# A change to a kernel

A Trainium2 kernel in raw Bass. Each change is traced through the code before it is run; then its result is given, and at the end why.

## The inputs

From the reference program:

~~~python
D_MODEL = 1024
BATCH = 1
SEQ = 1024
DEPTH = 1
DEC_BATCH = 8
DEC_SEQ = 1
PAST_LEN = 1024
PAGE_SIZE = 128
N_ADA = 6
EPS = 1e-6
NEG_INF = -1e30
ROPE_THETA = 500000.0
MLA_HEADS = 8
Q_LORA = 256
KV_LORA = 128
QK_NOPE = 64
QK_ROPE = 32
QK_DIM = QK_NOPE + QK_ROPE
V_HEAD = 64
LAT_DIM = KV_LORA + QK_ROPE
Q_BLOCK = 128
DIL_GROUPS = ((128, 1), (512, 4), (2048, 16))
N_DIL_GROUPS = 3
DIL_HEADS = 4
DIL_HEAD_DIM = 128
ROT_DIM = DIL_HEAD_DIM // 4
PEER_HEADS = 8
N_KEYS = 128
N_EXPERTS = N_KEYS * N_KEYS
PK_DIM = 256
PK_HALF = PK_DIM // 2
PEER_TOPK = 16
PEER_BLOCK = 256
O_KVL = Q_LORA
O_KR = O_KVL + KV_LORA
O_DIL = O_KR + QK_ROPE
O_GATE = O_DIL + 3 * N_DIL_GROUPS * DIL_HEADS * DIL_HEAD_DIM
IN_COLS = O_GATE + 2 * D_MODEL
MLA_OUT = MLA_HEADS * V_HEAD
DIL_OUT = DIL_HEADS * DIL_HEAD_DIM
kernel_name = 'hybrid_mla_dilated_peer_step'
~~~

The reference program's inputs, by name, type and shape:

~~~text
x_prompt: float32 [1, 1024, 1024]
x_sample: float32 [8, 1, 1024]
c_prompt: float32 [1, 1024]
c_sample: float32 [8, 1024]
cache_latent: float32 [1, 80, 128, 160]
state_dil0: float32 [1, 8, 128, 2, 4, 128]
state_dil1: float32 [1, 8, 512, 2, 4, 128]
state_dil2: float32 [1, 8, 1024, 2, 4, 128]
page_table: int32 [8, 8]
norm_mix_g: float32 [1, 1024]
norm_ffn_g: float32 [1, 1024]
w_ada: float32 [1, 1024, 6144]
b_ada: float32 [1, 6144]
w_in: float32 [1, 1024, 7072]
g_q_lora: float32 [1, 256]
g_kv_lora: float32 [1, 128]
w_uq: float32 [1, 256, 8, 96]
w_uk: float32 [1, 128, 8, 64]
w_uv: float32 [1, 128, 8, 64]
g_mla_qn: float32 [1, 96]
g_mla_kn: float32 [1, 96]
g_dil_qn: float32 [1, 128]
g_dil_kn: float32 [1, 128]
w_branch_mla: float32 [1, 512, 1024]
w_branch_dil: float32 [1, 512, 1024]
w_out: float32 [1, 1024, 1024]
w_pq: float32 [1, 1024, 2048]
sub_keys: float32 [1, 8, 2, 128, 128]
expert_u: float32 [1, 16384, 1024]
expert_v: float32 [1, 16384, 1024]
~~~

## The kernel

This version passes the check below. Parts that the changes do not touch are left out, as marked.

~~~python
from contextlib import ExitStack
import concourse.bass as bass
import math
import numpy as np
from concourse import mybir
F32 = mybir.dt.float32
F32R = mybir.dt.float32r
I32 = mybir.dt.int32
U32 = mybir.dt.uint32
BF16 = mybir.dt.bfloat16
ACT = mybir.ActivationFunctionType
ALU = mybir.AluOpType
AX = mybir.AxisListType
P = 128
D = 1024
KD = D // P
NPR = 1024
NSA = 8
# ... lines 19 to 22 left out
TILES = [(t * P, P) for t in range(NPR // P)] + [(NPR, NSA)]
EPS = 1e-6
NEG = -1e30
# ... lines 26 to 31 left out
NG, DH, DE = 3, 4, 128
GW = DH * DE
RH = 16
PAGE, NPAGE, PAST = 128, 8, 1024
PH, NK, TOPK = 8, 128, 16
EARLY, MIX_BATCHES = 2, 30
# ... lines 38 to 43 left out
class Steps:
# ... lines 45 to 52 left out
    def loop(self, i, per, first=0):
        self.base, self.per = self.n, per
        self.off = (i - first) * per if first else i * per
# ... lines 56 to 70 left out
def sub_slice(g, b, row0=0):
    first, step = sub_tokens(g, b)
    return slice(first - row0, first - row0 + step * (P - 1) + 1, step)
# ... lines 74 to 83 left out
def setup(nc, c, ctx, IN, OUT):
    def sem(name):
        return ctx.enter_context(nc.semaphore(name))
    def sb(name, shape, dt=F32):
        return ctx.enter_context(nc.sbuf_tensor(name, shape, dt))
    c.nc, c.IN, c.OUT = nc, IN, OUT
    c.psum = ctx.enter_context(nc.psum_tensor("banks", [P, 8, 512], F32))
    c.ps = [c.psum[:, i] for i in range(8)]
    c.vstep = Steps(sem("vector_step"))
# ... lines 93 to 98 left out
    c.dram = {}
    def scratch(name, shape):
        c.dram[name] = nc.dram_tensor(name, shape, F32, kind="Internal").ap()
    scratch("x1_dram", (P, KD, TOK))
    scratch("q_dil_sample", (NG, NSA * GW))
# ... lines 104 to 109 stand in the diff
    return [ctx.enter_context(c.nc.sbuf_tensor(name, shape, F32, side="right")) for name, shape in tensors.items()]
def same_place(c, ctx, shape, tensors, **side):
    found = []
    for name, dt in tensors[:-1]:
        with c.nc.sbuf_tensor(name, shape, dt, **side) as t:
            found.append(t)
    return found + [ctx.enter_context(c.nc.sbuf_tensor(tensors[-1][0], shape, tensors[-1][1], **side))]
# ... lines 117 to 128 left out
def add_bias(dve, c, first, products):
    tiles = slice(first * KD, (first + 2) * KD)
# ... lines 131 to 137 left out
def stage_ada_and_norm(c):
# ... lines 139 to 141 left out
    with ExitStack() as ctx:
# ... lines 143 to 145 left out
        sc, bT = c.silu_c, c.b_adaT
# ... lines 147 to 160 left out
        with nc.Block() as block:
# ... lines 162 to 200 left out
            def _(dve):
# ... lines 202 to 204 left out
                dve.tensor_tensor(sc[:], sig[:], cT[:], ALU.mult).then_inc(silu, 1)
# ... lines 206 to 227 left out
            def _(pe):
# ... lines 229 to 236 left out
                for n in range(NOW):
                    pe.wait_ge(w_in[n % SL], 16 * (n // SL + 1))
                    for k in range(KD):
                        ins = pe.matmul(out[:, n * (1 + NSA):(n + 1) * (1 + NSA)], w[n % SL][:, k, :],
                                        sc[:, k, :], start=(k == 0), stop=(k == KD - 1))
# ... lines 242 to 268 left out
def stage_mla_project(c):
    nc, IN, OUT = c.nc, c.IN, c.OUT
    HB = MH // 2
    NT = len(TILES)
    with ExitStack() as ctx:
# ... lines 274 to 292 left out
        A, B, KV, TR, KN, V, X0, X1 = c.ps
# ... lines 294 to 301 left out
        with nc.Block() as block:
            @block.sync
            def _(sp):
# ... lines 305 to 308 left out
                for i in range(4):
                    sp.wait_ge(lat_out[i], 16 * ((NT + 3 - i) // 4))
# ... lines 311 to 465 left out
            def _(dve):
# ... lines 467 to 516 left out
                dve.wait_ge(s["lat"], NT)
                dve.tensor_copy(c.lat_s[:], lat[(NT - 1) % 4][0:NSA, :])
def stage_attention(c, name, heads, width, QT, KT, V, span, finish, normed):
    nc = c.nc
    NT = NPR // P
# ... lines 522 to 530 left out
    with ExitStack() as ctx:
# ... lines 532 to 536 left out
        s = {t: c.sem(f"{name}_{t}") for t in "mm nmax exp turn copy pv out tile".split()}
        S = [c.ps[0:2], c.ps[2:4]]
# ... lines 539 to 560 left out
        with nc.Block() as block:
# ... lines 562 to 622 left out
            def _(dve):
                def maxima(u):
# ... lines 625 to 630 left out
                    at = (m0 % 4) * P
# ... lines 632 to 710 left out
def stage_mla_sample(c):
    nc, IN = c.nc, c.IN
    R = MH * NSA
# ... lines 714 to 716 left out
    M = P // 4
    with ExitStack() as ctx:
# ... lines 719 to 734 left out
        sc = sb("scores", [R, PAST + NSA])
# ... lines 736 to 741 left out
        s = {t: c.sem("ms_" + t) for t in ("prep qw kr tr trc kn sq red sc root inv invt invc new nmax "
                                           "exp norm pt ptc ctx ctxr ctxt ctxc out zero").split()}
        pages_in = [c.sem(f"ms_pages{b}") for b in range(NSA)]
        S = c.ps[6:8]
        with nc.Block() as block:
# ... lines 747 to 760 left out
            def _(pe):
# ... lines 762 to 781 left out
                for q in range(NQ):
# ... lines 783 to 795 left out
                    pe.matmul(S[half][0:R, :], qrz[:, b * R:(b + 1) * R], krT[q % 2][:, :],
                              start=False, stop=(b == NSA - 1)).then_inc(s["sc"], 1)
# ... lines 798 to 809 left out
                pe.transpose(c.ps[5][0:NSA, 0:R], sc[:, PAST:PAST + NSA], c.ident[0:R, 0:R]).then_inc(s["pt"], 1)
# ... lines 811 to 833 left out
            def _(act):
                def copies(q):
                    act.wait_ge(s["tr"], q + 1)
                    if q >= 2:
                        act.wait_ge(s["sc"], q - 1)
# ... lines 839 to 857 left out
                act.activation(sc[:], sc[:], ACT.Exp, bias=st[:, 0:1], accum_out=st[:, 1:2]).then_inc(s["exp"], 1)
# ... lines 859 to 867 left out
            def _(dve):
# ... lines 869 to 909 left out
                for i in range(2):
                    dve.wait_ge(s["sc"], 2 * NSA)
# ... lines 912 to 915 left out
                dve.tensor_reduce(st[:, 0:1], sc[:], AX.X, ALU.max, negate=True).then_inc(s["nmax"], 1)
                dve.wait_ge(s["exp"], 1)
                c.vstep(dve, dve.reciprocal(st[:, 2:3], st[:, 1:2]))
                dve.tensor_scalar(sc[:], sc[:], st[:, 2:3], None, ALU.mult).then_inc(s["norm"], 1)
# ... lines 920 to 1091 left out
class StoreOutput(Finish):
# ... lines 1093 to 1129 left out
    def sync(self, sp, o, s):
        for b in range(NPR // P):
            sp.wait_ge(s["out"], DH * (b + 1))
            sp.dma_start(self.c.dram["o_group"][self.g][sub_slice(self.g, b)], o[b % 2][:]).then_inc(self.used, 16)
        sp.wait_ge(self.used, self.per_tile * (NPR // P))
class StoreAndScore(StoreOutput):
# ... lines 1136 to 1163 left out
    def sync(self, sp, o, s):
        self.load(sp, 0)
        self.load(sp, 1)
        for b in range(NPR // P):
            sp.wait_ge(s["out"], DH * (b + 1))
            sp.dma_start(self.c.dram["o_group"][self.g][sub_slice(self.g, b)], o[b % 2][:]).then_inc(self.used, 16)
# ... lines 1170 to 1173 left out
class LastKeys:
# ... lines 1175 to 1177 left out
    def load_last(self, sp, room):
        g, n, step = NG - 1, P // 2, GROUPS[NG - 1][1]
        for i, landed in enumerate(self.landed):
            state = self.c.IN[f"state{g}"][2 * i:2 * i + 2, 0:step * (n - 1) + 1:step, 0:GW]
            for k in range(2):
                at = slice(k * n, (k + 1) * n)
                q = self.c.dram["q_dil_sample"][g, (2 * i + k) * GW:(2 * i + k + 1) * GW]
                sp.dma_start(room[at, 2 * i], state[k]).then_inc(landed, 16)
                sp.dma_start(room[at, 2 * i + 1], q.unsqueeze(0).to_broadcast([n, GW])).then_inc(landed, 16)
    def score_last(self, dve, i, room):
# ... lines 1188 to 1191 left out
        for k in range(2):
            at = slice(k * n, (k + 1) * n)
            ins = dve.tensor_reduce(c.scoresT[at, g, :, 2 * i + k], q[at].rearrange("p (h e) -> p h e", e=DE), AX.X, ALU.add)
        c.vstep(dve, ins)
class Combine(Finish):
    per_tile = 1
    turn_at = 3
    R, M, NT = DH * NSA, P // 4, NPR // P
# ... lines 1200 to 1207 left out
    def space(self, room, ctx):
        c, NT, R = self.c, self.NT, self.R
        at = 0
        flat = self.w[1][:].rearrange("p k n -> p (k n)")
        def take(*shape):
            nonlocal at
            n, at = math.prod(shape), at + math.prod(shape)
# ... lines 1215 to 1228 left out
        self.sc = sb("scores", [R, NG, P + NSA])
# ... lines 1230 to 1278 left out
    def after_output(self, dve, u, o, att):
# ... lines 1280 to 1308 left out
        if u == 13:
            dve.wait_ge(s["s_exp"], 1)
            c.vstep(dve, dve.reciprocal(self.st[0:R, 2:3], self.st[0:R, 1:2]))
            dve.tensor_scalar(self.sc[:], self.sc[:], self.st[0:R, 2:3], None, ALU.mult).then_inc(s["norm"], 1)
# ... lines 1313 to 1315 left out
    def mix(self, dve, b, o, att):
        c, s, x, e = self.c, self.s, self.x[b % 2], self.e[b % 2]
        dve.wait_ge(s["first"], b + 1)
# ... lines 1319 to 1332 left out
    def scaled(self, act, b):
# ... lines 1334 to 1339 left out
        ins.then_inc(s["first"], 1)
# ... lines 1341 to 1432 left out
def stage_mix(c):
    nc, IN = c.nc, c.IN
    KO, HP, G, NE = GW // P, 2 * PH, 2, EARLY * P
# ... lines 1436 to 1444 left out
    with ExitStack() as ctx:
# ... lines 1446 to 1457 left out
        sc, sc2 = (ring[:, 0, at:at + NE].rearrange("p (n e) -> p n e", e=NK) for at in (2 * NE, 3 * NE))
# ... lines 1459 to 1480 left out
        Q, S = c.ps[6], c.ps[7]
# ... lines 1482 to 1507 left out
        with nc.Block() as block:
            @block.sync
            def _(sp):
# ... lines 1511 to 1530 left out
                def keep(p):
                    for m in range(KD):
                        sp.wait_ge(s["out"], m + 1 if p == 0 else O1 + 2 * (m + 1))
                        sp.dma_start(c.dram["x1_dram"][:, m, own(p)], x[:, m, own(p)]).then_inc(s["stored"], 16)
# ... lines 1535 to 1571 left out
            def _(pool):
                pool.wait_ge(s["half_tile"], 1)
                for b in range(NB):
                    for j in range(G):
# ... lines 1576 to 1578 left out
                        at = c.expert0[:, b * G + j:b * G + j + 1]
# ... lines 1580 to 1583 left out
            def _(pe):
# ... lines 1585 to 1610 left out
                def projected(v):
# ... lines 1612 to 1615 left out
                    first = p * O1
# ... lines 1617 to 1635 left out
                def scores(n):
                    pe.wait_ge(s["q_copy"], n + 1)
                    if n:
                        pe.wait_ge(s["sc_copy"], n)
# ... lines 1640 to 1649 left out
                for u in range(S1, len(SUBS)):
                    gated(u)
                    if u == S1 + ROUTER_AT:
# ... lines 1653 to 1659 left out
                        for half, bank in enumerate((S, Q)):
                            pe.wait_ge(s["sc_copy"], HP)
# ... lines 1662 to 1669 left out
            def _(act):
# ... lines 1671 to 1703 left out
                def copied_scores(n):
# ... lines 1705 to 1707 left out
                    act.activation(sc, S[:, 0:NE].rearrange("p (t k) -> p t k", k=NK), ACT.Copy).then_inc(s["sc_copy"], 1)
# ... lines 1709 to 1760 left out
            def _(dve):
# ... lines 1762 to 1816 left out
                def picks(part):
                    if part < 4:
                        (pk.best_pairs if part % 2 == 0 else pk.indices)(dve, 0, part // 2)
                    if part == 1:
                        pk.experts(dve, 0, c.expert0, 0, PH // 2).then_inc(s["half_tile"], 1)
# ... lines 1822 to 1864 left out
                for z in range(len(SUBS) - S1):
# ... lines 1866 to 1869 left out
                    if z == ROUTER_AT:
                        for hp in range(HP):
                            dve.wait_ge(s["sc_copy"], hp + 1)
                            for part in range(4):
                                top16(part, hp)
                                dve.wait_ge(s["top"], hp * 4 + part + 1)
# ... lines 1876 to 1898 left out
class Picks:
    def __init__(self, c, ctx, order, name, expert, gate, space, axes=None):
# ... lines 1901 to 1905 left out
        self.best = sb("best", [P, PH, TOPK])
        self.besti = sb("besti", [P, PH, TOPK], U32)
# ... lines 1908 to 1913 left out
        self.axes = axes if axes is not None else sb("axes", [P, 2, PH, TOPK])
        self.st = sb("stats", [P, 2, PH])
        self.expert = expert or [c.expert0, sb("expert1", [P, PH * TOPK], U32)]
        self.gate = gate or [c.gate0] + [sb(f"gate{i}", [P, PH * TOPK]) for i in (1, 2)]
# ... lines 1918 to 1920 left out
    def best_pairs(self, dve, t, half):
        c, n = self.c, TILES[t][1]
        HH = PH // 2
# ... lines 1924 to 1926 left out
        for k in range(5):
            a0, na, nb = 2 ** k - 1, 2 ** k if k < 4 else 1, TOPK >> k
            shape = [n, HH, na, nb]
            ins = dve.tensor_tensor(C[0:n, :, k * TOPK:k * TOPK + na * nb].rearrange("p h (a b) -> p h a b", b=nb),
                                    c.top_of(t)[0][0:n, hs, 0, a0:a0 + na].unsqueeze(3).to_broadcast(shape),
                                    c.top_of(t)[0][0:n, hs, 1, 0:nb].unsqueeze(2).to_broadcast(shape), ALU.add)
# ... lines 1933 to 1936 left out
        for h in range(HH):
            dve.max_index(besti[0:n, h, 0:8], best[0:n, h, 0:8], C[0:n, h])
            ins = dve.match_replace(rest[0:n, h], best[0:n, h, 0:8], C[0:n, h], NEG)
# ... lines 1940 to 1943 left out
        for h in range(HH):
            ins = dve.max_index(besti[0:n, h, 8:16], best[0:n, h, 8:16], rest[0:n, h])
        c.vstep(dve, ins)
    def indices(self, dve, t, half):
        c, n = self.c, TILES[t][1]
        HH = PH // 2
# ... lines 1950 to 1955 left out
        c.vstep(dve, dve.tensor_copy(self.topf[0:n], c.top_of(t)[1][0:n, hs]))
# ... lines 1957 to 1972 left out
    def differences(self, dve, t):
# ... lines 1974 to 1976 left out
        dve.tensor_tensor(best[0:n], best[0:n], self.st[0:n, 0].unsqueeze(2).to_broadcast([n, PH, TOPK]),
                          ALU.subtract).then_inc(self.diff, 1)
    def exps(self, act, t):
        n = TILES[t][1]
        act.wait_ge(self.diff, self.order.index(t) + 1)
        act.activation(self.best[0:n], self.best[0:n], ACT.Exp).then_inc(self.exp, 1)
    def experts(self, dve, t, expert, first, heads):
        n = TILES[t][1]
        a = self.axes[0:n, :, first:first + heads].rearrange("p j h k -> p j (h k)")
        return dve.scalar_tensor_tensor(out=expert[0:n, first * TOPK:(first + heads) * TOPK], in0=a[:, 0],
                                        scalar=float(NK), in1=a[:, 1], op0=ALU.mult, op1=ALU.add)
    def finish(self, dve, t, gate, expert=None, first=0):
        c, n, at = self.c, TILES[t][1], self.order.index(t) + 1
        dve.wait_ge(self.exp, at)
        c.vstep(dve, dve.tensor_reduce(self.st[0:n, 0], self.best[0:n], AX.X, ALU.add))
        c.vstep(dve, dve.reciprocal(self.st[0:n, 1], self.st[0:n, 0]))
        ins = dve.tensor_tensor(gate[0:n].rearrange("p (h k) -> p h k", k=TOPK), self.best[0:n],
                                self.st[0:n, 1].unsqueeze(2).to_broadcast([n, PH, TOPK]), ALU.mult)
        if expert is not None:
            c.vstep(dve, ins)
            ins = self.experts(dve, t, expert, first, PH - first)
        ins.then_inc(self.done, 1)
        dve.wait_ge(self.done, at)
def stage_ffn(c):
    nc, IN, OUT = c.nc, c.IN, c.OUT
    HP = 2 * PH
    NT = len(TILES)
    NE = EARLY * P
    CL = (TOK - NE) // 2
    LATE = list(range(EARLY, NT))
    SPARSE, DENSE = [0, 1, 2, 3, 4, NT - 1], [5, 6, 7]
    NS = len(SPARSE)
    TAIL = NS - 1
    D0, ND = TILES[DENSE[0]][0], P * len(DENSE)
    G, RB = 2, 5
    RS = G * RB
    PER = PH * TOPK // G
    TAILB = PH * TOPK * NSA // P // G
    batches = [(i, b) for i in range(NS) for b in range(0 if i else MIX_BATCHES, TAILB if i == TAIL else PER)]
    first = [batches.index((i, 0 if i else MIX_BATCHES)) for i in range(NS)] + [len(batches)]
    ORDER = [1] + DENSE + [2, 3, 4, NT - 1]
    ON_PE = 2
    BP = first[ON_PE]
    DB = 3
    LATE_PER = 3
    PICK0, HOT0, HOTS = HP * LATE_PER + 3, HP * LATE_PER + 8, 3
    HALF0 = HP // 2 * LATE_PER + 12
    QUADS = ND // 4
    BQ = GBLK // 4
    DENSE0 = BP
# ... lines 2027 to 2031 left out
    PIECES |= {PICK0 + k - 2: (DENSE[0], k) for k in range(2, 5)}
    PIECES |= {PICK0 + at + 2 * k: (t, k) for t, at in zip(DENSE[1:], (4, 14)) for k in range(5)}
    PIECES |= {PICK0 + 27 + 3 * k: (2, k) for k in range(5)}
    PIECES |= {first[i + 1] - 12 + 2 * k: (SPARSE[i + 1], k) for i in range(ON_PE, TAIL - 1) for k in range(5)}
# ... lines 2036 to 2042 stand in the diff
        n, k = divmod(B - DENSE0, 3)
        return 2 * n + k if 0 <= 2 * n + k < NK and n >= 0 and k < 2 else None
    def quads_at(B):
        return range((B - HOT0) * HOTS, (B - HOT0 + 1) * HOTS) if HOT0 <= B < HOT0 + QUADS // HOTS else ()
    FEW, FEW_AT, MANY_AT = 3, HOT0 - 2, HOT0 + (QUADS - BQ) // HOTS + 6
    place = [B % FEW if FEW_AT <= B < MANY_AT else (B - (0 if B < FEW_AT else first[TAIL])) % RB for B in range(len(batches))]
    uses = [place[0:B + 1].count(place[B]) for B in range(len(batches))]
    last = [max((n for n in range(B) if place[n] == place[B]), default=None) for B in range(len(batches))]
    TURNS = [max(dense_at(B) or 0 for B in range(DENSE0, first[n + 1] + OUT_AT + 1)) for n in range(1, TAIL - 1)]
    with ExitStack() as ctx:
        sb = lambda t, shape, dt=F32: ctx.enter_context(nc.sbuf_tensor("ff_" + t, shape, dt))
        pk = Picks(c, ctx, ORDER, "pk_", None, None, None,
                   c.spare[:, 16 * P:18 * P].rearrange("p (j h k) -> p j h k", j=2, k=TOPK))
        ring = sb("rows", [P, RS, 2 * D])
        rows = [ring[:, i] for i in range(RS)]
        h_row = [sb(f"h_row{i}", [P, D]) for i in range(2)]
        acc = [c.acc0, sb("acc1", [P, D])]
# ... lines 2060 to 2065 stand in the diff
        ts = sb("tail_y", [P, KD, NSA])
        ownerT = sb("ownerT", [P, NSA])
        pick_t = sb("pick_tail", [P, TAILB * G], U32)
        gate_t = sb("gate_tail", [P, TAILB * G])
        room = sb("room", [P, NK * GBLK])
        part = lambda at, n: room[:, at:at + n]
        w = [part(i * D, D).rearrange("p (k e) -> p k e", e=P) for i in range(2)]
        transit = [part((4 + i) * D, D) for i in range(NS - 2)]
        keys = part(2 * D, HP * NK).rearrange("p (n e) -> p n e", e=NK)
        qT = [part(4 * D + i * 2 * CL, 2 * CL) for i in range(2)]
        sc = part(4 * D + 4 * CL, len(LATE) * NK).rearrange("p (n e) -> p n e", e=NK)
        sc2 = part(5 * D + 4 * CL, len(LATE) * NK).rearrange("p (n e) -> p n e", e=NK)
        second = ring[:, FEW * G:FEW * G + 4].rearrange("p r f -> p (r f)")
        stage = [t.rearrange("p (a n) -> p a n", n=GBLK) for t in (second, part(0, NK * GBLK))]
        u = [part(i * D, D).rearrange("p (k e) -> p k e", e=P) for i in range(4)]
        v = [part((4 + i) * D, D) for i in range(4)]
        hot1 = [c.h2[:, r, 0:4 * NK].rearrange("p (q e) -> p q e", e=NK) for r in range(RQ)]
        hot2 = [c.h2[:, RQ + r, 0:4 * NK].rearrange("p (q e) -> p q e", e=NK) for r in range(RQ)]
        pick_last = c.spare[:, DB * G * P + D:DB * G * P + D + P]
        pick_places = [c.h2[:, n, 4 * P:5 * P] for n in range(KD)] + [pick_last]
        pick = lambda j, at: pick_places[3 * j + at // P][:, at % P:at % P + 1]
# ... lines 2087 to 2093 left out
        w_in = [c.sem(f"ff_w_in{i}") for i in range(2)]
        u_in, v_in = ([c.sem(f"ff_{t}_in{i}") for i in range(4)] for t in "uv")
        h_out = [c.sem(f"ff_h_out{i}") for i in range(2)]
        g_part = [c.sem(f"ff_g_part{i}") for i in range(8)]
        g_in, g_out = ([c.sem(f"ff_{t}{i}") for i in range(2)] for t in ("g_in", "g_out"))
# ... lines 2099 to 2105 stand in the diff
        Y = [c.psum[:, 2 * j:2 * j + 2] for j in range(len(DENSE))]
        SD = c.psum[:, 6]
        TT = (T, SD)
        gate2 = c.mod[:, 5]
        gates = c.dram["gates_dram"]
        half_rows = [slice(h * 512, (h + 1) * 512) for h in range(2)]
        def x1_at(n):
            return (n % 3, n // 3 + 1) if n <= TAIL else (n - TAIL + 2, 1)
        def top16(dve, part, tiles, hp):
            T = lambda t, a: c.top_of(t)[0][0:TILES[t][1], hp // 2, hp % 2, a:a + 8]
# ... lines 2116 to 2121 stand in the diff
                    dve.max_index(I(t, 0), T(t, 0), sc[0:n, i])
                    ins = dve.match_replace(sc2[0:n, i], T(t, 0), sc[0:n, i], NEG)
                elif part == 2:
                    ins = dve.max(T(t, 8), sc2[0:n, i])
# ... lines 2126 to 2131 stand in the diff
                sp.dma_start(keys, IN["keysT"]).then_inc(s["keys_in"], 16)
                sp.dma_start(ownerT[:], IN["ownerT"]).then_inc(s["small_in"], 16)
                for n in range(HP):
                    if n >= 2:
                        sp.wait_ge(s["q_mm"], n - 1)
                    sp.dma_start(w[n % 2], IN["w_pq"][n]).then_inc(w_in[n % 2], 16)
                    if n == 1:
                        for i in range(2, NS):
                            t0, m = TILES[SPARSE[i]]
                            sp.wait_ge(s["h_copy"], i)
                            sp.dma_start(c.dram["h_rows"][t0:t0 + m], transit[i - 2][0:m]).then_inc(h_out[i % 2], 16)
                KL = QUADS // BQ - 1
                for k in range(KL):
                    sp.wait_ge(s["hot_copy"], (k + 1) * BQ)
                    sp.dma_start(gates[k].rearrange("p a n -> p (a n)"), stage[k % 2].rearrange("p a n -> p (a n)"))\
                      .then_inc(g_out[k % 2], 16)
                sp.wait_ge(s["hot_copy"], QUADS)
                for i in range(8):
                    cut = slice(i * NK // 8, (i + 1) * NK // 8)
# ... lines 2151 to 2153 left out
                def load_u(e):
                    if e < 4:
                        sp.wait_ge(g_part[e], 16)
                    else:
                        sp.wait_ge(s["s_mm"], e - 3)
# ... lines 2159 to 2161 left out
                for e in range(NK):
                    if e + 2 < NK:
                        load_u(e + 2)
                    if e % 2 == 0:
                        f = e // 2
                        if f >= 2:
                            sp.wait_ge(s["d_a"], e - 2)
                        sp.wait_ge(g_part[e * 8 // NK], 16)
# ... lines 2170 to 2174 left out
                    else:
                        sp.wait_ge(s["y_mm"], e - 3)
                    sp.dma_start(v[e % 4], IN["v"][e]).then_inc(v_in[e % 4], 16)
                    if e == TAIL_OUT:
                        sp.wait_ge(pk.done, len(ORDER))
                        sp.dma_start(c.dram["tail_pick"], pk.expert[TAIL % 2][0:NSA]).then_inc(s["tail_out"], 16)
                        sp.dma_start(c.dram["tail_gate"], pk.gate[TAIL % 2][0:NSA]).then_inc(s["tail_out"], 16)
                    if e == TAIL_BACK:
                        sp.wait_ge(s["tail_out"], 32)
                        for dst, src in ((pick_t, "tail_pick"), (gate_t, "tail_gate")):
                            sp.dma_start(dst[:], c.dram[src].rearrange("t (s g) -> (t s) g", g=TAILB * G))\
                                .then_inc(s["tail_in"], 16)
            @block.gpsimd
            def _(pool):
                for B, (i, b) in enumerate(batches):
                    t0, n = TILES[SPARSE[i]]
                    if b == 0 and 1 <= i < TAIL:
                        pool.wait_ge(pk.done, ORDER.index(SPARSE[i]) + 1)
# ... lines 2193 to 2196 left out
                    if last[B] in ON_VEC:
                        pool.wait_ge(s["early"], by_vec(last[B]) * G)
                    elif last[B] is not None and last[B] < BP:
                        pool.wait_ge(s["psum"], by_pe(last[B]))
                    elif last[B] is not None:
                        pool.wait_ge(s["sum"], (last[B] - BP + 1) * G)
                    picks = pick_t if i == TAIL else pk.expert[i % 2]
                    for j in range(G):
                        r = place[B] * G + j
                        at = picks[:, b * G + j:b * G + j + 1]
                        pool.indirect_dma_start(out=rows[r][:, :], out_offset=None, in_=IN["uv"][:, :],
                                                in_offset=bass.IndirectOffsetOnAxis(ap=at, axis=0))\
                            .then_inc(rows_in[r], 16)
                    if i == TAIL:
                        continue
                    if b == 10 and 1 <= i:
# ... lines 2213 to 2215 left out
                        pool.wait_ge(s["dot"], first[i])
                        src, dst = c.dram["h_rows"][t1:t1 + m], h_row[(i + 1) % 2]
# ... lines 2218 to 2225 left out
            def _(dve):
                def picks(t, part):
                    i = SPARSE.index(t) if t in SPARSE else None
# ... lines 2229 to 2231 left out
                        pk.differences(dve, t)
                    if part == 4:
                        pk.finish(dve, t, pk.gate[2 if i is None else i % 2], None if i is None else pk.expert[i % 2])
                pk.prepare(dve)
                def early_sums(B):
# ... lines 2237 to 2243 stand in the diff
                        if n:
                            dve.wait_ge(s["early"], n)
                        if fresh and j == 0:
                            ins = dve.tensor_scalar(y[:], v, weight, None, ALU.mult)
# ... lines 2248 to 2250 left out
                        ins.then_inc(s["early"], 1)
                def sums(B):
# ... lines 2253 to 2255 left out
                    for j in range(G):
# ... lines 2257 to 2261 left out
                        else:
                            dve.wait_ge(s["sum"], (B - BP) * G + j)
# ... lines 2264 to 2266 left out
                def add_out(n, t):
# ... lines 2268 to 2272 left out
                    for half in range(2):
                        dve.wait_ge(s["turn"], 2 * n + half + 1)
                        f = slice(half * KD // 2, (half + 1) * KD // 2)
                        if t == NT - 1:
# ... lines 2277 to 2284 left out
                for B, (i, b) in enumerate(batches):
                    if B in first[0:2]:
# ... lines 2287 to 2297 left out
                    if B - 1 in ON_VEC:
                        early_sums(B - 1)
                    hp, part = divmod(B - 3, LATE_PER)
                    if 0 <= hp < HP:
                        if part == 0:
                            dve.wait_ge(s["sc_copy"], hp + 1)
# ... lines 2304 to 2309 stand in the diff
                            dve.wait_ge(s["p_copy"], min(ORDER.index(t) - 1, len(DENSE)))
                        picks(t, part)
                    if B == TURN0:
                        add_out(0, SPARSE[0])
                    for q in quads_at(B):
                        if q % (P // 4) == 0:
                            dve.wait_ge(s["p_copy"], q // (P // 4) + 1)
                        if q >= RQ:
                            dve.wait_ge(s["hot_mm"], q - RQ + 1)
                        for k in range(4):
                            at = 4 * q + k
                            ins = dve.tensor_scalar(hot1[q % RQ][:, k], c.iota[:], pick(0, at), pick(2, at),
                                                    ALU.is_equal, ALU.mult)
                        ins.then_inc(s["hot1"], 1)
                        if q % 2:
                            continue
                        at, four = 4 * q, [P, 4, NK]
                        dve.tensor_tensor(hot2[q % RQ], c.iota[:].unsqueeze(1).to_broadcast(four),
                                          pick_places[3 + at // P][:, at % P:at % P + 4].unsqueeze(2).to_broadcast(four),
                                          ALU.is_equal).then_inc(s["hot2"], 1)
                    e = dense_at(B)
                    if e is not None:
                        dve.wait_ge(g_in[e // 2 % 2], 32 * (e // 4 + 1))
                        dve.wait_ge(s["d_gelu"], e + 1)
                        if e >= 2:
                            dve.wait_ge(s["y_mm"], e - 1)
                        dve.tensor_tensor(blocks(ad[e % 2]), blocks(ge[e % 2]), g2[e // 2 % 2][:, :, :, e % 2], ALU.mult)\
                           .then_inc(s["d_a"], 1)
                    if b == OUT_AT and 2 <= i < TAIL:
                        add_out(i - 1, SPARSE[i - 1])
                    if B > BP:
# ... lines 2341 to 2344 left out
                for k, t in enumerate(DENSE):
                    add_out(NS + k, t)
            @block.scalar
            def _(act):
                def queries(n, width, chunks):
                    if n >= 2:
                        act.wait_ge(s["sc_mm"], n - 1)
                    act.wait_ge(s["q_mm"], n + 1)
                    for i in range(chunks):
                        ins = act.activation(qT[n % 2][:, i * width:(i + 1) * width], Q[:, i, 0:width], ACT.Copy)
                    ins.then_inc(s["q_copy"], 1)
# ... lines 2356 to 2361 stand in the diff
                        m = min(4, full - i)
                        ins = act.activation(sc[:, i:i + m],
                                             S[:, i // 4, 0:m * NK].rearrange("p (t k) -> p t k", k=NK), ACT.Copy)
                    if full < len(tiles):
# ... lines 2366 to 2371 stand in the diff
                    act.wait_ge(s["dot"], B + 1)
                    act.activation(act_of[:, place[B]], dots[:, place[B]], ACT.Gelu).then_inc(s["gelu"], 1)
                    act.wait_ge(s["gelu"], B + 1)
                    for j in range(G):
# ... lines 2376 to 2378 left out
                    if i < ON_PE and B not in ON_VEC:
                        n = by_pe(B) - 1
                        act.wait_ge(s["a"], B + 1)
                        if n >= DB:
                            act.wait_ge(s["psum"], n - DB + 1)
# ... lines 2384 to 2386 left out
                def load_x1(n, t):
# ... lines 2388 to 2391 left out
                    act.dma_start(x1[k][:, :, 0:m], c.dram["x1_dram"][:, :, t0:t0 + m]).then_inc(x_in[k], 16)
# ... lines 2393 to 2397 left out
                def sum_copy(i):
                    act.wait_ge(s["psum"], by_pe(first[i + 1] - 1))
                    act.activation(acc[i][:].rearrange("p (a q) -> p a q", a=2), A, ACT.Copy).then_inc(s["accc"], 1)
                for k, i in enumerate(ROWS_ORDER):
                    n = TILES[SPARSE[i]][1]
                    for half in range(2):
# ... lines 2404 to 2406 left out
                        if half == 0:
                            ins.then_inc(s["d_turn"], 1)
                    ins.then_inc(s["h_copy"], 1)
                for B, (i, b) in enumerate(batches):
                    hp, part = divmod(B, LATE_PER)
                    if hp < HP and part == LATE_PER - 1:
                        if hp == 0:
                            for k in range(2):
                                act.wait_ge(h_out[k], 16 * (NS - 2) // 2)
                        queries(hp, CL, 2)
# ... lines 2417 to 2420 left out
                        store_out(i - 1, SPARSE[i - 1])
                    if i == TAIL - 1 and b in (40, 42):
                        n = TAIL - 1 + (b - 40) // 2
                        load_x1(n, SPARSE[n])
                    if b == 0 and 1 <= i <= ON_PE:
# ... lines 2426 to 2431 stand in the diff
                        k = DENSE.index(PIECES[B - 1][0])
                        act.wait_ge(s["p_mm"], k + 1)
                        for j in range(3):
                            ins = act.activation(pick_places[3 * j + k], T[:, j * P:(j + 1) * P], ACT.Copy)
                        ins.then_inc(s["p_copy"], 1)
                    for q in quads_at(B):
                        if q % 2 == 0:
                            continue
                        if q % (P // 4) == 1:
                            act.wait_ge(s["p_copy"], q // (P // 4) + 1)
                        if q >= RQ:
                            act.wait_ge(s["hot_mm"], q - RQ + 1)
# ... lines 2444 to 2446 left out
                        act.activation(hot2[q % RQ], hot2[q % RQ], ACT.Relu, scale=-1.0, bias=1.0)\
                           .then_inc(s["hot2_act"], 1)
                    for q in quads_at(B - 1):
                        if q % BQ == 0:
                            if q == 0:
                                act.wait_ge(s["psum"], by_pe(FEW_AT - 1))
# ... lines 2453 to 2458 stand in the diff
                        at = 4 * (q % BQ)
                        act.activation(stage[q // BQ % 2][:, :, at:at + 4].rearrange("p a n -> p n a"),
                                       HB[q % QB].rearrange("p (n a) -> p n a", a=NK), ACT.Copy)\
                           .then_inc(s["hot_copy"], 1)
                    e = dense_at(B + 1)
                    if e is not None:
                        act.wait_ge(s["s_mm"], e + 1)
                        if e >= 2:
                            act.wait_ge(s["d_a"], e - 1)
                        act.activation(ge[e % 2], SD[:, 0:ND], ACT.Gelu).then_inc(s["d_gelu"], 1)
                act.wait_ge(s["sum"], (first[TAIL] - BP) * G)
                for j, t in enumerate(DENSE):
                    load_x1(NS + j, t)
                for j, t in enumerate(DENSE):
                    act.wait_ge(s["y_mm"], NK)
                    dst = rows[j][:, 0:D].rearrange("p (a q) -> p a q", a=2)
                    if j == 0:
                        act.wait_ge(s["sum"], (len(batches) - BP) * G)
                    act.activation(dst, Y[j], ACT.Copy).then_inc(s["d_out"], 1)
                for n, t in enumerate(SPARSE[TAIL - 1:] + DENSE):
# ... lines 2479 to 2482 left out
            def _(pe):
                def scores(n, tiles):
                    pe.wait_ge(s["q_copy"], n + 1)
                    if n:
                        pe.wait_ge(s["sc_copy"], n)
                    t00 = TILES[tiles[0]][0]
                    for i, t in enumerate(tiles):
                        t0, m = TILES[t]
                        ins = pe.matmul(S[0:m, i // 4, (i % 4) * NK:(i % 4 + 1) * NK], qT[n % 2][:, t0 - t00:t0 - t00 + m],
                                        keys[:, n % HP, :], start=True, stop=True)
                    ins.then_inc(s["sc_mm"], 1)
                def turn_out(n, t):
                    m = TILES[t][1]
                    if n < ON_PE:
                        pe.wait_ge(s["accc"], n + 1)
                    elif n < TAIL:
                        pe.wait_ge(s["sum"], (first[n + 1] - BP) * G)
                    elif n == TAIL:
                        pe.wait_ge(s["sum"], (len(batches) - BP) * G)
                        pe.wait_ge(s["small_in"], 16)
                    else:
                        pe.wait_ge(s["d_out"], n - TAIL)
# ... lines 2505 to 2518 left out
                for k, i in enumerate(ROWS_ORDER):
                    t0, n = TILES[SPARSE[i]]
                    for half in range(2):
                        if k:
                            pe.wait_ge(s["h_copy"] if half else s["d_turn"], k)
# ... lines 2524 to 2528 left out
                def late_queries(hp, k):
                    n = hp
# ... lines 2531 to 2539 left out
                def turn_picks(k):
                    pe.wait_ge(pk.done, ORDER.index(DENSE[k]) + 1)
# ... lines 2542 to 2546 left out
                    for j, src in enumerate((ax[:, 0], ax[:, 1], pk.gate[2][:])):
                        ins = pe.transpose(T[:, j * P:(j + 1) * P], src, c.ident[:, :])
                    ins.then_inc(s["p_mm"], 1)
                def hots(q):
                    pe.wait_ge(s["hot1"], q + 1)
                    pe.wait_ge(s["hot2_act"] if q % 2 else s["hot2"], q // 2 + 1)
                    if q >= QB:
                        pe.wait_ge(s["hot_copy"], q - QB + 1)
                    elif q == 0:
                        pe.wait_ge(s["sc_copy"], HP)
                    for k in range(4):
                        ins = pe.matmul(HB[q % QB][:, k * NK:(k + 1) * NK], hot2[q % RQ][:, k], hot1[q % RQ][:, k],
                                        start=True, stop=True)
                    ins.then_inc(s["hot_mm"], 1)
                for B, (i, b) in enumerate(batches[0:BP]):
                    hp, part = divmod(B, LATE_PER)
                    if hp < HP:
                        for k in ((0, 1, 2), (3, 4, 5), (6, 7))[part]:
                            late_queries(hp, k)
                        if part == LATE_PER - 1:
                            scores(hp, LATE)
                    if B - 1 in PIECES and PIECES[B - 1][1] == 4 and PIECES[B - 1][0] in DENSE:
                        turn_picks(DENSE.index(PIECES[B - 1][0]))
                    if B == TURN0:
                        turn_out(0, SPARSE[0])
                    if B not in ON_VEC:
                        n = by_pe(B) - 1
# ... lines 2574 to 2576 left out
                        if B + 1 == first[i + 1]:
                            pe.wait_ge(s["early"], by_vec(B) * G)
                            for half in range(2):
                                pe.matmul(A[:, half], c.ident[:, :], acc[i][:, half_rows[half]], start=False, stop=False)
                        for j in range(G):
                            r = place[B] * G + j
                            ends = dict(start=(B in first[0:ON_PE] and j == 0), stop=(B + 1 == first[i + 1] and j == G - 1))
# ... lines 2584 to 2586 left out
                        ins.then_inc(s["psum"], 1)
                    for q in quads_at(B):
                        hots(q)
                def dense_scores(e):
                    pe.wait_ge(u_in[e % 4], 16 * (e // 4 + 1))
                    if e:
                        pe.wait_ge(s["d_gelu"], e)
                    for k in range(KD):
                        ins = pe.matmul(SD[:, 0:ND], u[e % 4][:, k, :], hd[:, k, :], start=(k == 0), stop=(k == KD - 1))
                    ins.then_inc(s["s_mm"], 1)
                pe.wait_ge(s["hot_copy"], QUADS)
                dense_scores(0)
                for e in range(NK):
# ... lines 2600 to 2602 left out
                    pe.wait_ge(s["d_a"], e + 1)
                    if e == 0:
                        pe.wait_ge(s["accc"], ON_PE)
# ... lines 2606 to 2609 left out
                    ins.then_inc(s["y_mm"], 1)
# ... lines 2611 to 2617 left out
def build_program(nc, IN, OUT, upto=99, dbg=None):
    with ExitStack() as ctx:
# ... lines 2620 to 2625 left out
        with ExitStack() as outs, ExitStack() as early:
            at = 0
            def take(*shape):
                nonlocal at
                n, at = math.prod(shape[1:]), at + math.prod(shape[1:])
# ... lines 2631 to 2641 left out
            TOPS, KO = (len(TILES) - EARLY) * PH * 2 * TOPK, MH * VH // P
# ... lines 2643 to 2707 left out
        c.top_of = lambda t: (own[:, 0, t], own[:, 1, t].bitcast(U32)) if t < EARLY else (top[:, t - EARLY], topi[:, t - EARLY])
# ... lines 2709 to 2729 left out
def lay_out(x):
# ... lines 2731 to 2763 left out
    at = np.arange(P) // (P // NSA) == np.arange(NSA)[:, None]
# ... lines 2765 to 2802 left out
~~~

## The check

Each version is built for the chip and then run in the instruction-level simulator with its race detector on. The run must end, and the outputs must be finite and agree with the reference within bounds. A version can fail by a data race, a semaphore race, a deadlock, NaN or inf, wrong values, a read of memory that it has not written, or a refusal by the build. The simulator fills memory that was never written with NaN and refuses most reads of bytes that still belong to an earlier tile.

## Change 1, to the kernel above

~~~diff
--- before.py
+++ after.py
@@ -104,6 +104,7 @@
     scratch("o_group", (NG - 1, NPR, GW + 2 * DH))
     scratch("tail_gate", (NSA, PH * TOPK))
     scratch("h_rows", (TOK, D))
+    scratch("late_scores", (P, 3, 2 * PH, NK))
     scratch("gates_dram", (3 * P // GBLK, P, NK, GBLK))
     c.dram["tail_pick"] = nc.dram_tensor("tail_pick", (NSA, PH * TOPK), U32, kind="Internal").ap()
 def right_side(c, ctx, tensors):
@@ -2036,7 +2037,13 @@
     PIECES |= {first[TAIL] - 30 + 2 * k: (NT - 1, k) for k in range(5)}
     TAIL_OUT, TAIL_BACK = 118, 122
     ROWS_ORDER = [0] + list(range(2, NS)) + [1]
-    ON_VEC = list(range(LATE_PER, first[1] - 1, LATE_PER)) + list(range(first[1] + 2, HP * LATE_PER + 1, LATE_PER))
+    EVERY = 2
+    ON_VEC = [B for i in range(ON_PE) for B in range(first[i] + 1, min(first[i + 1] - 1, HP * LATE_PER), EVERY)]
+    KEPT = [3, 4, NT - 1]
+    CHUNK = 4
+    TOP_AT = {B0 + 2 * CHUNK * (hp // CHUNK) + hp % CHUNK: (n, hp)
+              for n, B0 in enumerate((first[2] + 4, first[3] + 4, first[4] + 2)) for hp in range(HP)}
+    LOAD_AT = {B - CHUNK: at for B, at in TOP_AT.items() if at[1] % CHUNK == 0}
     by_pe = lambda B: B + 1 - by_vec(B)
     by_vec = lambda B: len([n for n in ON_VEC if n <= B])
     def dense_at(B):
@@ -2060,6 +2067,8 @@
         x1 = [c.spare[:, DB * G * P:DB * G * P + D].rearrange("p (k n) -> p k n", n=P), c.h2[:, :, 3 * P:4 * P], c.h2[:, :, 4 * P:5 * P]]
         x1 += [rows[8 + i // 2][:, i % 2 * D:(i % 2 + 1) * D].rearrange("p (k n) -> p k n", n=P) for i in range(3)]
         diag = c.spare[:, 0:DB * G * P].rearrange("p (b j e) -> p b j e", j=G, e=P)
+        kept = c.spare[:, 0:CHUNK * NK].rearrange("p (h e) -> p h e", e=NK)
+        kept2 = c.spare[:, CHUNK * NK:(CHUNK + 1) * NK]
         dots = sb("dots", [P, RB, G])
         act_of = sb("gelu", [P, RB, G])
         a = sb("a", [P, RB, G])
@@ -2099,7 +2108,7 @@
         x_in, stored = ([c.sem(f"ff_{t}{i}") for i in range(6)] for t in ("x_in", "stored"))
         s = {n: c.sem("ff_" + n) for n in ("keys_in q_mm q_copy sc_mm sc_copy top small_in tail_out tail_in "
                                            "h_mm h_copy h_in dot gelu a diag psum accc sum turn half p_mm p_copy hot1 hot2 "
-                                           "hot_mm hot_copy s_mm d_gelu d_a y_mm d_out d_turn early hot2_act half_tile").split()}
+                                           "hot_mm hot_copy s_mm d_gelu d_a y_mm d_out d_turn early hot2_act half_tile kept_out kept_in kept_top").split()}
         Q, S, T = c.psum[:, 0:2], c.psum[:, 2:4], c.psum[:, 7]
         HB = [c.psum[:, i] for i in range(QB)]
         A = c.psum[:, 4:6]
@@ -2116,6 +2125,8 @@
             I = lambda t, a: c.top_of(t)[1][0:TILES[t][1], hp // 2, hp % 2, a:a + 8]
             for i, t in enumerate(tiles):
                 n = TILES[t][1]
+                if t in KEPT:
+                    continue
                 if part == 0:
                     ins = dve.max(T(t, 0), sc[0:n, i])
                 elif part == 1:
@@ -2126,6 +2137,15 @@
                 else:
                     ins = dve.max_index(I(t, 8), T(t, 8), sc2[0:n, i])
             ins.then_inc(s["top"], 1)
+        def kept_top16(dve, t, hp):
+            n = TILES[t][1]
+            of = lambda k, at: c.top_of(t)[k][0:n, hp // 2, hp % 2, at:at + 8]
+            x, y = kept[0:n, hp % CHUNK], kept2[0:n]
+            c.vstep(dve, dve.max(of(0, 0), x))
+            dve.max_index(of(1, 0), of(0, 0), x)
+            c.vstep(dve, dve.match_replace(y, of(0, 0), x, NEG))
+            c.vstep(dve, dve.max(of(0, 8), y))
+            dve.max_index(of(1, 8), of(0, 8), y).then_inc(s["kept_top"], 1)
         with nc.Block() as block:
             @block.sync
             def _(sp):
@@ -2237,7 +2257,7 @@
                     i = batches[B][0]
                     y = acc[i]
                     dve.wait_ge(s["a"], B + 1)
-                    fresh = i and B - LATE_PER not in ON_VEC
+                    fresh = i and B - EVERY not in ON_VEC
                     for j in range(G):
                         r, n = place[B] * G + j, (by_vec(B) - 1) * G + j
                         v, weight = rows[r][:, D:2 * D], a[:, place[B], j:j + 1]
@@ -2304,6 +2324,11 @@
                         for q in ((0,), (1,), (2, 3))[part]:
                             top16(dve, q, LATE, hp)
                             dve.wait_ge(s["top"], hp * 4 + q + 1)
+                    if B in TOP_AT:
+                        k, hp = TOP_AT[B]
+                        dve.wait_ge(s["kept_in"], 16 * ((k * HP + hp) // CHUNK + 1))
+                        kept_top16(dve, KEPT[k], hp)
+                        dve.wait_ge(s["kept_top"], k * HP + hp + 1)
                     if B in PIECES:
                         t, part = PIECES[B]
                         if part == 1 and ORDER.index(t) > 1:
@@ -2356,6 +2381,7 @@
                 def scores(n, tiles):
                     if n:
                         act.wait_ge(s["top"], 4 * n)
+                        act.wait_ge(s["kept_out"], 32 * n)
                     act.wait_ge(s["sc_mm"], n + 1)
                     full = len([t for t in tiles if TILES[t][1] == P])
                     for i in range(0, full, 4):
@@ -2366,6 +2392,10 @@
                         at = full % 4 * NK
                         ins = act.activation(sc[0:NSA, full], S[0:NSA, full // 4, at:at + NK], ACT.Copy)
                     ins.then_inc(s["sc_copy"], 1)
+                    act.wait_ge(s["sc_copy"], n + 1)
+                    k = LATE.index(KEPT[0])
+                    act.dma_start(c.dram["late_scores"][:, 0:2, n], sc[:, k:k + 2]).then_inc(s["kept_out"], 16)
+                    act.dma_start(c.dram["late_scores"][0:NSA, 2, n], sc[0:NSA, len(LATE) - 1]).then_inc(s["kept_out"], 16)
                 def weights(B):
                     i, b = batches[B]
                     gt = gate_t if i == TAIL else pk.gate[i % 2]
@@ -2426,6 +2456,15 @@
                         sum_copy(i - 1)
                     if hp < HP and part == LATE_PER - 1:
                         scores(hp, LATE)
+                    if B in LOAD_AT:
+                        k, hp0 = LOAD_AT[B]
+                        n = TILES[KEPT[k]][1]
+                        if k or hp0:
+                            act.wait_ge(s["kept_top"], k * HP + hp0)
+                        else:
+                            act.wait_ge(s["psum"], by_pe(BP - 1))
+                            act.wait_ge(s["kept_out"], 32 * HP)
+                        act.dma_start(kept[0:n], c.dram["late_scores"][0:n, k, hp0:hp0 + CHUNK]).then_inc(s["kept_in"], 16)
                     if B in PIECES and PIECES[B][1] == 3:
                         pk.exps(act, PIECES[B][0])
                     if B - 1 in PIECES and PIECES[B - 1][1] == 4 and PIECES[B - 1][0] in DENSE:
@@ -2453,6 +2492,7 @@
                                 act.wait_ge(s["early"], len(ON_VEC) * G)
                             elif q == BQ:
                                 act.wait_ge(s["top"], 4 * HP)
+                                act.wait_ge(s["kept_out"], 32 * HP)
                             else:
                                 act.wait_ge(g_out[q // BQ % 2], 16 * (q // BQ // 2))
                         act.wait_ge(s["hot_mm"], q + 1)
~~~

### Trace

1. The hunks, in order.
 - New DRAM scratch `late_scores` of (128, 3, 16, 128).
 - `ON_VEC` is rebuilt with `EVERY = 2`; new `KEPT`, `CHUNK`, `TOP_AT`, `LOAD_AT`.
 - `kept` and `kept2` alias `c.spare` columns 0:512 and 512:640, inside `diag`.
 - Semaphores `kept_out`, `kept_in`, `kept_top`.
 - `top16` skips tiles 3, 4, 8; `kept_top16` does them on VectorE.
 - `fresh` uses `EVERY`.
 - VectorE runs `kept_top16` at batches in `TOP_AT`.
 - ScalarE `scores` waits `kept_out`, then stores three tiles of `sc` by two DMAs.
 - ScalarE issues chunk loads at `LOAD_AT`.
 - A `kept_out` wait is added at `q == BQ`.

2. Constants. `PER` = 128/2 = 64, `TAILB` = 4, `MIX_BATCHES` = 30, so `first` = [0, 34, 98, 162, 226, 290, 294]; `BP` = 98, `HP` = 16. New `ON_VEC` is 1, 3, ..., 31 (16 entries) and 35, 37, ..., 47 (7 entries), 23 in all. Batches 0, 34 (`start`) and 33, 97 (`stop`) stay on PE, so the accumulation group still begins and ends with printed flags.

3. Does `fresh` still mark one batch? For i=0 it is 0, so `acc0` is carried on. At B=35, B-2=33 is not in `ON_VEC`: fresh. At 37, 35 is in it: not fresh. `n = (by_vec(B) - 1) * G + j` gives 0, 1 for B=1 and 32, 33 for B=35, each waiting on the prior `early` count. PE at B=33 waits `by_vec(33) * G` = 32, reached at VectorE iteration 32. This closes.

4. Can the denser `early_sums` deadlock? VectorE at iteration 3hp+2 may now run `early_sums(3hp+1)` before `top16`, while ScalarE's `scores(hp)` at its iteration 3hp+2 waits `top >= 4*hp`. The call of `weights` is in a left-out line. Every other part of the ScalarE loop is printed, so that call sits in the gap after `queries`, ahead of `sum_copy` and `scores`. PE multiplies batch B in its own iteration B, and `queries(hp)` waits for PE's late queries of iteration 3hp+2, behind PE batch 3hp+1. When 3hp+1 is a PE batch, `weights(3hp+1)` must precede that `queries`, hence run in ScalarE iteration 3hp+1. The `a` count for B=3hp+1 therefore comes before the `scores` wait. For B=3hp+2, `early_sums` runs at VectorE iteration 3hp+3, after all of `top16` for hp-1 at iterations 3hp to 3hp+2. No cycle.

5. Row slots. With place B%5 below 54, the gather for B waits on B-5: `last[B] in ON_VEC` waits `by_vec(last[B]) * G`, given at VectorE iteration B-4, before VectorE can need the rows of B. From 54 the place is B%3; the last users of places 0 to 2 are 50, 51, 52, and of 3, 4 are 53, 49, none in `ON_VEC`. The `stage[0]` writer waits `len(ON_VEC) * G` = 46. `diag` slots follow `by_pe`, which recounts. Closed.

6. Storing the scores. `LATE` = 2..8, so `k = LATE.index(3)` = 1 and `sc[:, 1:3]` is tiles 3 and 4 on 128 partitions; `sc[0:NSA, 6]` is tile 8 on 8 rows. Both sides are [128, 2, 128] and [8, 128]. ScalarE waits its own `sc_copy >= n+1` before issuing, and the Trainium skill's ScalarE queue is strict FIFO, so the earlier copies of that call precede the incremented one. This closes the read of `sc`.

7. Can `sc` be overwritten while a store reads it? `scores(n)` waits `32 * n`, the full sum of both DMAs of every earlier call, and no newer store is in flight at that wait. The skill's DMA page warns that an intermediate value of a shared semaphore says nothing; only full totals are awaited here. After n=15, the next writer over `sc` (floats 5648:6544 of `room`) is `stage[1]`, at `q == BQ`, which waits 32*16 = 512. The later `u` and `v` loads hang behind `hot_copy`. Closed.

8. Loads into `kept`. Tile 3: loads at 98, 106, 114, 122; picks at 102–105, 110–113, 118–121, 126–129. Tile 4: loads at 162, 170, 178, 186. Tile 8: loads at 224, 232, 240, 248, picks 228–231 up to 252–255. The load at 106 waits `kept_top >= 4`, raised at VectorE 102–105, none of which needs ScalarE past 105. The load at 162 waits 16, at 224 waits 32, at 248 waits 44. No cycle.

9. `kept_in`: VectorE waits 16*((16k+hp)//4 + 1), i.e. 16 for the first chunk, 80 for tile 4's first, 192 for the last. A new load leaves only after `kept_top` shows the previous chunk consumed, so one DMA at most feeds the semaphore. That also orders the overwrite of `kept` against its reads.

10. Who still uses `diag` under `kept`? PE reads it up to batch 97. The first load waits `psum >= by_pe(97)` = 75; `sum_copy(1)` just above has the same wait, so it adds no cycle. ScalarE's visible `diag` branch requires `i < ON_PE`, over by then. `kept2` is written by VectorE after `kept_in`, which follows that wait. Other visible spare users start at 768 (`x1[0]`), 1792 (`pick_last`) and 2048 (axes). The definitions of `g2`, `ge`, `ad` are left out, so their place is not shown.

11. DRAM read. The first load also waits `kept_out >= 512`, so all 16 stores have landed. Tile 8 reads only rows 0:8, which were written; rows 8:128 of plane 2 are never read.

12. `kept_top16` hazards. `max` is awaited by `vstep` before `max_index` and `match_replace`; `match_replace` is awaited before `max` of `y`, and that before the last `max_index`. Its `kept_top` is awaited before the next call, so `y` is not rewritten early. Operands are fp32 rows of 128 in SBUF, the same row width as in `top16`. VectorE may do these.

13. `top16` now ends on tile 7 (index 5), so `ins` exists and `top` still rises once per part. The tops of 3, 4, 8 are needed by pieces at 150, 214 and 260; they are complete at 129, 193 and 255. Tile 2, needed at 78, is not skipped. The rebinding of `hp` in the VectorE loop comes after its only visible use.

14. Space: no SBUF or PSUM tensor is added; three semaphores are, and their total cannot be formed. The riskiest access is the load into `kept` over `diag`, closed by `act.wait_ge(s["psum"], by_pe(BP - 1))`. No fault was found; the forecast is a pass, with the hidden placements as residual doubt.

Verdict before the run: it passes the check (chance of passing: 83 in 100).

### Result

The version passed the check.

## Why change 1 passed

A near version failed with a data race:

~~~text
RaceCondition: Single-core race (core 0)
WRITE(ff_room) without proper synchronization with prior op READ(ff_room) that updates ff_kept_out to 512, but this WRITE only waited on ff_kept_out >= 480. The prior op is SDMA packets on HWDGE queue of Activation (qActDynamicHW) engines 0,1,2,3,4,5,6,7 (#38 on engine 0).
Prior Instruction I-26290 : ACT DMACopy out=[dt.float32@late_scores_set+6016:[[6144, 8], [1, 128]]] in=[dt.float32@ff_room_set+6416:[[8192, 8], [1, 128]]] queue=qActDynamicHW mode=Copy oob_is_err=True cce_op=AluOpType.bypass single_packet=False ant_dge_precooked=True  update:S[ff_kept_out]+=16
[cut]
~~~

From that version to this one:

~~~diff
--- before.py
+++ after.py
@@ -2493,4 +2493,5 @@
                             elif q == BQ:
                                 act.wait_ge(s["top"], 4 * HP)
+                                act.wait_ge(s["kept_out"], 32 * HP)
                             else:
                                 act.wait_ge(g_out[q // BQ % 2], 16 * (q // BQ // 2))
~~~

The place most likely to break was the reuse of `room` after the last stores. `sc` occupies floats 5648:6544 of `room`, and `stage[1]` is `part(0, NK * GBLK)`, all 8192 floats. Before the change, the printed reads of `sc` came from VectorE, so at `q == BQ` (q = 16) the wait `top >= 4 * HP` covered them. The change adds an asynchronous reader: two stores per `scores(n)`, issued by ScalarE. ScalarE's issue order does not finish them. The skill's DMA page makes the full completion count the ordering.

Inside the loop, `act.wait_ge(s["kept_out"], 32 * n)` protects the next call. After n = 15 no such call follows, so the added `act.wait_ge(s["kept_out"], 32 * HP)` at `q == BQ` must wait for 512.

The near version lacks only that line. Its message fits: the read at `ff_room` offset 6416 is `sc[0:NSA, 6]` (5648 + 768), and the destination offset 6016 is plane 2, n = 15 (4096 + 1920). The write had waited only for 480 = 32 * 15, the wait in `scores(15)`. The writing instruction is cut from the message; it is likely the `stage[1]` copy at q = 16. The deciding rule comes from the DMA page, and the message applies it.

On a chip. No chip run of this version is shown, and a pass in the simulator leaves that open.

The trace in hindsight. The forecast was right. Step 7 decided it, naming `stage[1]` as the next writer over `sc` and 512 as its wait.

False steps:
- Step 4: "Every other part of the ScalarE loop is printed"; lines inside its `quads_at(B)` loop are left out too.
- Step 5: "From 54 the place is B%3"; that ends at 87, since `MANY_AT` is 88.
- Step 11: "all 16 stores"; 16 calls make 32 DMAs, and 512 counts those.

Step 4 also inferred the place of the `weights` call from left-out lines, and step 10 left `g2`, `ge` and `ad` unplaced. The pass settles both doubts for the simulator. Step 14 ranked the `kept` load as riskiest, while the near version broke at step 7's access.

To carry over. When a change adds a DMA that reads a buffer formerly read only by compute, find the next writer of those bytes after the last trip, not just the next trip, and check that it waits for the DMA's full completion count.
